# A change to a kernel

A Trainium2 kernel in raw Bass. Each change is traced through the code before it is run; then its result is given, and at the end why.

## The inputs

From the reference program:

~~~python
D_MODEL = 1024
BATCH = 1
SEQ = 512
DEPTH = 2
N_MIXERS = 2
N_LRU = (DEPTH + 1) // 2
N_FOX = DEPTH // 2
D_RNN = D_MODEL
LRU_BLOCKS = 16
LRU_BLOCK_DIM = D_RNN // LRU_BLOCKS
CONV_WIDTH = 4
LRU_C = 8.0
N_HEADS = 16
HEAD_DIM = D_MODEL // N_HEADS
Q_BLOCK = 128
D_FF = 4 * D_MODEL
EPS = 1e-6
NEG_INF = -1e30
N_A = DEPTH // 2
N_B = DEPTH - N_A
HEAD_DIM_2 = 64
N_HEADS_2 = D_MODEL // HEAD_DIM_2
N_META = 16
BLOCK = 128
PAD = BLOCK - N_META
D_DECAY_LORA = max(32, int(round(1.8 * D_MODEL ** 0.5 / 32)) * 32)
D_AAA_LORA = max(32, int(round(1.8 * D_MODEL ** 0.5 / 32)) * 32)
D_MV_LORA = max(32, int(round(1.3 * D_MODEL ** 0.5 / 32)) * 32)
D_GATE_LORA = max(32, int(round(0.6 * D_MODEL ** 0.8 / 32)) * 32)
D_FF_2 = int(math.ceil(8 * D_MODEL / 3 / 256)) * 256
CONV_WIDTH_2 = 3
GN_EPS = 64e-5
RMS_EPS = 1e-6
_drawn_inputs = setup_inputs
def setup_inputs(seed=0):
    out = dict(first_inputs(seed))
    for name, value in second_inputs(seed + 1).items():
        if name != "x":
            out[name + "_2"] = value
    return out
def setup_inputs(seed=0):
    import zlib
    import numpy as np
    out = dict(_drawn_inputs(seed))
    spreads = {}
    factors = {'mix_norm': 3.589,
     'lru_b_r': 4.889,
     'lru_b_i': 3.22,
     'fox_q_gain': 8.0,
     'fox_k_gain': 8.0,
     'norm_mix_g_2': 5.287,
     'norm_ffn_g_2': 5.079,
     'ffn_conv_b_2': 24.083,
     'rw_w1_2': 8.0,
     'rw_w2_2': 8.0,
     'rw_a0_2': 4.724,
     'rw_a1_2': 4.767,
     'rw_a2_2': 4.781,
     'rw_lnx_g_2': 64.0,
     'rw_lnx_b_2': 64.0,
     'kv_norm_g_2': 29.882,
     'final_norm_g_2': 8.089,
     'rw_kk_2': 2.825}
    for name, (base, spread) in spreads.items():
        noise = np.random.default_rng([zlib.crc32(name.encode()), seed]).standard_normal(out[name].shape)
        drawn = base * np.exp(spread * noise) if base else spread * noise
        out[name] = __import__('jax').numpy.asarray(drawn.astype(out[name].dtype))
    for name, factor in factors.items():
        out[name] = (out[name] * factor).astype(out[name].dtype)
    return out
~~~

## The kernel

This version passes the check below. Parts that the changes do not touch are left out, as marked.

~~~python
from contextlib import ExitStack
import concourse.bass as bass
from concourse import mybir
F32 = mybir.dt.float32
ALU = mybir.AluOpType
ACT = mybir.ActivationFunctionType
AX = mybir.AxisListType.X
P = 128
D = 1024
KT = D // P
SEQ = 512
META = 16
TOK = SEQ + META
HEADS = 16
HD = 64
# ... lines 16 to 22 left out
NCH = (TOK + CH - 1) // CH
STOP = None
RING = 4
KC = 11
GW = 256
NB = 4
class Psum:
    def __init__(self):
        self.readers = []
        self.base = {}
    def add(self, name, readers):
        self.base[name] = len(self.readers)
        self.readers += readers
    def read_out(self, g):
        return sum(r == self.readers[g] for r in self.readers[:g + 1])
class Weights:
    def __init__(self):
        self.units = []
        self.base = {}
    def add(self, name, units):
        self.base[name] = len(self.units)
        self.units += units
    def landed(self, u):
        return 16 * sum(len(self.units[v][0]) for v in range(u % RING, u + 1, RING))
# ... lines 47 to 50 left out
def plan_product(k, name, src, cols, readers, kc=None):
# ... lines 52 to 54 left out
    groups = []
# ... lines 56 to 59 left out
    if isinstance(readers, str):
        readers = [readers] * nt
# ... lines 62 to 68 left out
    units, done = [], k.psum.base[name]
    for n, (c, w) in enumerate(groups):
        if norm and n == 1:
            done += 1
        for k0 in range(0, nk, kc):
            nkk = min(kc, nk - k0)
            copies = []
            full = min(rows - k0 * P, nkk * P) // P
# ... lines 77 to 81 left out
            last = k0 + nkk == nk
# ... lines 83 to 90 left out
    k.products[name] = (rows, nk, kc, groups)
# ... lines 92 to 94 left out
def product(pe, k, name, rhs, ready, after=None, width=None):
    rows, nk, kc, groups = k.products[name]
    g = k.psum.base[name]
    u = k.weights.base[name]
    first = True
    for c, w in groups:
        nt = tiles(w)
        for k0 in range(0, nk, kc):
            nkk = min(kc, nk - k0)
            pe.wait_ge(k.w_landed[u % RING], k.weights.landed(u))
            slot = k.ring[:, u % RING]
            for j in range(nt):
# ... lines 107 to 110 left out
                for kk in range(nkk):
                    kt = k0 + kk
# ... lines 113 to 119 left out
                if k0 + nkk == nk:
                    mm.then_inc(k.full, 1)
# ... lines 122 to 128 left out
        first = False
        if after:
            after(g)
def take(pe, k, g):
    if g >= NB:
        o = g - NB
        pe.wait_ge(k.read[k.psum.readers[o]], k.psum.read_out(o))
def filled(eng, k, g):
    eng.wait_ge(k.full, g + 1)
def was_read(eng, k, g):
    if isinstance(g, tuple):
        eng.wait_ge(*g)
        return
    eng.wait_ge(k.read[k.psum.readers[g]], k.psum.read_out(g))
def freed(k, g, ins):
    ins.then_inc(k.read[k.psum.readers[g]], 1)
ONE, TWO, SEVEN, SIX, FOUR, FIVE, THREE = range(7)
class Steps:
    def __init__(self, sem, base):
        self.sem, self.base = sem, base
    def wait(self, eng, n):
        eng.wait_ge(self.sem, self.base + n)
def weight_steps(k, groups):
    k.n_weight_sums += 4 * groups
    return Steps(k.weight_summed, k.n_weight_sums - 4 * groups)
def input_steps(k, n):
    k.n_input_sums += n
    return Steps(k.input_summed, k.n_input_sums - n)
def plan_seven(k, name, src, pairs, row0=0, nk=None, s1_apart=True):
    nk = nk or tiles(src.shape[0])
    norm, k.norm_due = k.norm_due, None
    one = ["act"] + ["dve"] * 6
    k.psum.add(name, one[:2])
    if norm:
        k.psum.add(norm, ["act"])
    k.psum.readers += one[2:] + one * (len(pairs) - 1)
    whole = nk <= KT
    k.sevens[name] = (pairs, nk, whole, norm)
    rows = src[row0 * P:(row0 + nk) * P, :]
    units = []
    for n, (c1, c2) in enumerate(pairs):
        def until(i):
            return ("full", seventh(k, name, n, i) + 1)
        if whole:
            for c, i in ((c1, SIX), (c2, FOUR)):
                units.append(([(0, P, 0, nk, GW, rows[:, c:c + GW].rearrange("(t p) n -> p t n", p=P))], until(i)))
        else:
            for c, odd, i in ((c1, 0, SIX if s1_apart else FIVE), (c1, 1, SIX), (c2, 0, SEVEN), (c2, 1, FOUR)):
                half = rows[:, c:c + GW].rearrange("(t q p) n -> q p t n", q=2, p=P)[odd]
                units.append(([(0, P, 0, nk // 2, GW, half)], until(i)))
    k.weights.add(name, units)
    return norm
def seventh(k, name, n, i):
    return k.psum.base[name] + 7 * n + i + (1 if k.sevens[name][3] and (n or i >= SEVEN) else 0)
def weight_blocks(k, name, n):
    pairs, nk, whole, norm = k.sevens[name]
    u = k.weights.base[name]
    if whole:
        a, b = (k.ring[:, (u + 2 * n + i) % RING] for i in range(2))
        return a[:, 0:nk:2, :], a[:, 1:nk:2, :], b[:, 0:nk:2, :], b[:, 1:nk:2, :]
    return [k.ring[:, (u + 4 * n + i) % RING, 0:nk // 2, :] for i in range(4)]
def block_landed(eng, k, name, n, block):
# ... lines 191 to 206 stand in the diff
            if i in (ONE, TWO):
                block_landed(pe, k, name, n, i)
            if i == SEVEN:
                summed.wait(pe, 4 * n + 1)
            if i == SIX:
                summed.wait(pe, 4 * n + 4)
            take(pe, k, seventh(k, name, n, i))
        todo = [ONE, TWO, SEVEN, SIX, FOUR, FIVE, THREE]
        if n == 0:
            todo = todo[2:]
            begin(ONE)
            begin(TWO)
            for kk in range(half):
                for i in (ONE, TWO):
                    ready(i, kk)
                    for j in range(2):
                        mm = multiply(i, j, kk)
                    if kk == half - 1:
                        mm.then_inc(k.full, 1)
            if norm:
                sum_squares(pe, k, norm)
        for i in todo:
            begin(i)
            for j in range(2):
                for kk in range(half):
                    if n == 0 and j == 0:
                        ready(i, kk)
                    mm = multiply(i, j, kk)
# ... lines 235 to 251 stand in the diff
        summed.wait(dve, N + 2)
        dve.tensor_tensor(s4, a12, s2, ALU.subtract).then_inc(summed.sem, 1)
        if s1 is None:
            filled(dve, k, seventh(k, name, n, ONE))
        dve.tensor_tensor(a11 if s1 is None else s1, s2, a11, ALU.add).then_inc(summed.sem, 1)
def in_place(X, T, a, b, hw):
    return T[3][:, a:b, :] if len(T) > 3 else X[:, 2 * a:2 * b:2, hw:2 * hw]
def input_sums(dve, X, T, a, b, hw, parts, done, which=(0, 1, 2, 3)):
    b11, b12 = X[:, 2 * a:2 * b:2, 0:hw], X[:, 2 * a:2 * b:2, hw:2 * hw]
    b21, b22 = X[:, 2 * a + 1:2 * b:2, 0:hw], X[:, 2 * a + 1:2 * b:2, hw:2 * hw]
    t1, t2, t4 = (t[:, a:b, :] for t in T[:3])
    t3 = in_place(X, T, a, b, hw)
    for i in which:
        if i:
            parts.wait(dve, done + min(i, 2))
        o, x, y, op = ((t3, b22, b12, ALU.subtract), (t2, t3, b11, ALU.add), (t4, t2, b21, ALU.subtract),
                       (t1, b22, t2, ALU.subtract))[i]
        dve.tensor_tensor(o, x, y, op).then_inc(parts.sem, 1)
NEEDS = {SEVEN: 1, SIX: 2, FOUR: 3, FIVE: 4}
def keep_first(act, k, name, n, t, hw):
    g = seventh(k, name, n, ONE)
    filled(act, k, g)
    if n:
        was_read(act, k, seventh(k, name, n - 1, THREE))
    freed(k, g, act.copy(t, k.pp[g % NB][:, :, 0:hw]))
def combine(dve, k, name, n, t, u, hw, add, before=None, middle=None, late=None):
    before = before or (lambda e, q, w: None)
    def bank(i):
        g = seventh(k, name, n, i)
        filled(dve, k, g)
        return g, k.pp[g % NB][:, :, 0:hw]
    was_read(dve, k, seventh(k, name, n, ONE))
    before(dve, (0, 0), t)
    g, y = bank(TWO)
    add(dve, (0, 0), t, y, ALU.add, g)
    g, y = bank(SEVEN)
    freed(k, g, dve.tensor_tensor(u, t, y, ALU.add))
    was_read(dve, k, g)
    g, y = bank(SIX)
    link(dve, k, dve.tensor_tensor(u, u, y, ALU.add))
    freed(k, g, dve.tensor_tensor(t, t, y, ALU.add))
    was_read(dve, k, g)
    before(dve, (1, 0), u)
    before(dve, (1, 1), u)
    g, y = bank(FOUR)
    add(dve, (1, 0), u, y, ALU.subtract, g)
    g, y = bank(FIVE)
    add(dve, (1, 1), u, y, ALU.add, None)
    freed(k, g, dve.tensor_tensor(t, t, y, ALU.add))
    was_read(dve, k, g)
    if middle:
        middle(dve)
    if late:
        late(dve)
    before(dve, (0, 1), t)
    g, y = bank(THREE)
    add(dve, (0, 1), t, y, ALU.add, g)
def halves(ap):
    return ap.rearrange("p (h n) -> p h n", h=2)
def build(nc, A, out):
    k = K()
    k.nc = nc
    k.A = A
    k.out = out
    k.psum, k.weights, k.products, k.n_used = Psum(), Weights(), {}, 0
    with ExitStack() as ctx:
        def sb(name, shape):
            return ctx.enter_context(nc.sbuf_tensor(name, shape, F32))
        def sem(name):
            return ctx.enter_context(nc.semaphore(name))
        k.sem = sem
        k.pp = [ctx.enter_context(nc.psum_tensor(f"pp{i}", [P, 2, 512], F32)) for i in range(NB)]
# ... lines 324 to 331 left out
        k.small = sb("small", [P, 64])
# ... lines 333 to 339 left out
        k.ring = k.arena[:, 0:RING * KC * GW].rearrange("p (s t n) -> p s t n", s=RING, t=KC)
# ... lines 341 to 344 left out
        def work(at, *shape):
            n = 1
            for s in shape:
                n *= s
            assert at + n <= k.NW, (at, n, k.NW)
            v = k.arena[:, k.w0 + at:k.w0 + at + n]
            if len(shape) == 2:
                v = v.rearrange("p (a b) -> p a b", a=shape[0])
            if len(shape) == 3:
                v = v.rearrange("p (a b c) -> p a b c", a=shape[0], b=shape[1])
            return v
        k.work = work
        k.w_landed = [sem(f"w_landed{i}") for i in range(RING)]
        k.used = sem("w_used")
        k.full = sem("psum_full")
# ... lines 360 to 378 left out
        def _(sp):
# ... lines 380 to 387 left out
        def _(pool):
# ... lines 389 to 394 left out
        def _(pe):
# ... lines 396 to 399 left out
        def _(act):
# ... lines 401 to 406 left out
        def _(dve):
# ... lines 408 to 411 left out
def link(dve, k, ins):
    k.n_step += 1
    ins.then_inc(k.step, 1)
# ... lines 415 to 443 left out
def plan_params(k):
    at, k.col, copies = 0, {}, []
    for name, ap in param_rows(k.A):
        n = ap.shape[0] // P
        k.col[name] = at
        done = 0
# ... lines 450 to 467 left out
def load_rows(eng, k, first):
    for c in k.param_copies:
        if (c[0] == 0) != first:
            continue
        landed = k.rows_landed if first else k.rest_landed
        if len(c) == 4:
            t, r, m, src = c
            eng.dma_start(k.prow[r:r + m, t, :], src).then_inc(landed, 16)
        else:
            t, r, m, src, h = c
            eng.dma_start(k.prow[r:r + 1, t, h * HD:(h + 1) * HD], src).then_inc(landed, 16)
# ... lines 479 to 482 left out
def load_later_inputs(sp, k):
# ... lines 484 to 489 left out
    sp.dma_start(k.small[0:HEADS, 48:49], k.A["fox_b_f"].rearrange("a n -> n a")).then_inc(k.rest_landed, 16)
def load_weights(sp, k, first, last):
    for u in range(first, last):
        copies, _ = k.weights.units[u]
        if u in k.hold:
            sp.wait_ge(k.hold[u][0], k.hold[u][1])
        if u >= RING:
            what, value = k.weights.units[u - RING][1]
            sp.wait_ge(k.full if what == "full" else k.used, value)
        for p0, p1, t0, t1, w, src in copies:
            sp.dma_start(k.ring[p0:p1, u % RING, t0:t1, 0:w], src).then_inc(k.w_landed[u % RING], 16)
def make_constants(pool, k):
# ... lines 502 to 508 left out
    pool.memset(k.small[:, 40:41], EPS).then_inc(k.made, 1)
    pool.memset(k.small[:, 41:42], GN_EPS).then_inc(k.made, 1)
# ... lines 511 to 540 left out
        def keep(at, op, base, pattern, row, fill=0.0):
# ... lines 542 to 560 left out
def stage_turn_inputs(k):
# ... lines 562 to 565 left out
    def pe(e):
        e.wait_ge(k.made, MADE)
        e.wait_ge(k.rows_landed, 16 * sum(c[0] == 0 for c in k.param_copies))
        e.transpose(k.pp[gp % NB][:, 0, 0:P], k.prow[:, 0, :], k.ident[:, :]).then_inc(k.full, 1)
        e.wait_ge(k.loaded, 16 * 5)
        for f in range(KT):
# ... lines 572 to 575 left out
            mm.then_inc(k.full, 1)
# ... lines 577 to 580 left out
        mm.then_inc(k.full, 1)
# ... lines 582 to 595 left out
def turn_other_rows(pe, k):
# ... lines 597 to 601 left out
    mm.then_inc(k.full, 1)
def sum_squares(pe, k, name):
    n, hw = k.norms[name]
# ... lines 605 to 612 left out
    mm.then_inc(k.full, 1)
def turn_roots(pe, k, name, spans, tail=False):
# ... lines 615 to 622 left out
    mm.then_inc(k.full, 1)
def keep_roots(dve, k, name, spans, tail=False):
# ... lines 625 to 629 left out
    full = [t for t, (a, b) in enumerate(spans) if b - a == P]
# ... lines 631 to 639 left out
def root(act, k, name):
    g, hw = k.psum.base[name], k.norms[name][1]
    filled(act, k, g)
    freed(k, g, act.activation(halves(k.rs[:, 0:2 * hw]), k.pp[g % NB][:, :, 0:hw], ACT.Sqrt, bias=k.small[:, 40:41],
                               scale=1.0 / D))
def stage_scale(k, gains, t0, outs=None, square=False, late=False, last=False):
# ... lines 646 to 650 left out
    hw = W // 2
    k.norms[name] = (n, hw)
    k.norm_due = name
    src = k.x_before = list(k.x_ready)
# ... lines 655 to 657 left out
    def scale(e, f):
        was_read(e, k, src[f])
        for gain, o, ready in zip(gains, outs, (k.h_ready, k.kvn_ready)):
            e.tensor_scalar(o[:, f, t0:TOK], k.x[:, f, t0:TOK], pcol(k, gain, f), None, ALU.mult).then_inc(ready, 1)
# ... lines 662 to 693 left out
def h_tile(k, t0, src=None):
    src = src if src is not None else k.h[:, :, 1:TOK + 1]
    hw = (TOK - t0) // 2
    return lambda kt, h: src[:, kt, t0 + h * hw:t0 + (h + 1) * hw]
def h_wait(pe, k, base):
    return lambda kt: pe.wait_ge(k.h_ready, base + kt + 1)
def residual(k, name, t0, scaled=False):
    g = k.psum.base[name]
    hw = (TOK - t0) // 2
# ... lines 703 to 723 left out
def plan_pairs(k, name, scaled):
    k.x_name, k.x_ready = name, []
    for n in range(2):
        second = (k.x_written, k.n_x + 1)
        first = (k.x_written, k.n_x + 2) if scaled else seventh(k, name, n, THREE)
# ... lines 729 to 732 left out
def residual_adds(k, name, n, t0, hw, product=None, last=True):
    def quarter(q):
# ... lines 735 to 744 left out
    def add(e, q, w, y, op, g):
        x = quarter(q)
        ins = e.tensor_tensor(x, x, y, op)
        if g is None:
            ins.then_inc(k.x_written, 1)
        else:
            freed(k, g, ins)
        then(e, q)
    def add_scaled(e, q, w, y, op, g):
        x = quarter(q)
        ins = e.tensor_tensor(product, w, y, op)
# ... lines 756 to 761 left out
        ins = e.tensor_tensor(x, x, product, ALU.add)
        if last and q[1]:
            ins.then_inc(k.x_written, 1)
# ... lines 765 to 770 left out
def stage_lru(k):
    t0, hw = META, SEQ // 2
# ... lines 773 to 779 left out
    KH = KT // 2
    T_ = [k.ring[:, 0:KH, KT + i, 0:hw] for i in range(3)]
    S_ = [k.work(i * KH * GW, KH, GW) for i in range(3)]
# ... lines 783 to 786 left out
    xb, xc, r, i, T, gate = k.xb, k.xc, k.lr, k.li, k.lT, k.lgate
    made, lam_s, conv, ix_s, ta, m2_s, ms_s, gelu, y_s = (k.sem("lru_" + n) for n in (
# ... lines 789 to 794 left out
    def pe(e):
# ... lines 796 to 798 left out
        for f in range(KT):
            e.wait_ge(conv, f + 1)
            for j in range(2):
# ... lines 802 to 806 left out
                mm.then_inc(k.full, 1)
        product(e, k, "lru_gate", h_tile(k, t0), lambda kt: None)
        def ready_out(i, kk):
            if i in (ONE, TWO):
                e.wait_ge(y_s, 2 * kk + i + 1)
            elif i in NEEDS:
                oin_s.wait(e, 4 * kk + NEEDS[i])
        product_seven(e, k, "lru_out", gate, S_, T_, hw, ready_out, osum_s)
    def act(e):
# ... lines 816 to 818 left out
        e.activation(le, la, ACT.Exp, scale=-1.0).then_inc(lam_s, 1)
# ... lines 820 to 832 left out
        for f in range(KT):
            e.activation(T[:, f, :], r[:, f, :], ACT.Tanh, scale=nc8[:, f:f + 1]).then_inc(ta, 1)
            e.wait_ge(ix_s, f + 1)
            e.activation(xc[:, f, :], r[:, f, :], ACT.Exp, scale=c16[:, f:f + 1]).then_inc(ta, 1)
            e.wait_ge(ta, 3 * f + 2)
            e.activation(r[:, f, :], r[:, f, :], ACT.Exp, scale=c8[:, f:f + 1]).then_inc(ta, 1)
        for f in range(KT):
            e.wait_ge(m2_s, f + 1)
            e.activation(T[:, f, :], T[:, f, :], ACT.Sqrt).then_inc(ms_s, 1)
# ... lines 842 to 847 left out
    def dve(e):
# ... lines 849 to 880 left out
        for f in range(KT):
            e.wait_ge(ta, 3 * f + 3)
            e.scalar_tensor_tensor(T[:, f, :], xc[:, f, :], 1.0, T[:, f, :], ALU.add, ALU.mult).then_inc(m2_s, 1)
# ... lines 884 to 893 left out
        for part in range(2):
            weight_sums(e, k, "lru_out", 0, S_, osum_s, part)
        gated(KT - 1)
        for n in range(2):
            before, add = residual_adds(k, "lru_out", n, t0, hw)
            combine(e, k, "lru_out", n, to, uo, hw, add, before,
                    middle=(lambda e: weight_sums(e, k, "lru_out", 1, S_, osum_s, 0)) if n == 0 else None,
                    late=(lambda e: weight_sums(e, k, "lru_out", 1, S_, osum_s, 1)) if n == 0 else None)
# ... lines 902 to 909 left out
def stage_mlp(k, l):
    t0, hw = META, SEQ // 2
# ... lines 912 to 917 left out
    NU, KU, KD = FF // (2 * GW), KT // 2, NF // 4
    hid = k.work(0, NF, SEQ)
    at = NF * SEQ
# ... lines 921 to 926 left out
    X = k.h[:, :, 1 + t0:1 + TOK]
    hid_a, hid_b = hid[:, 0:NF // 2, :], hid[:, NF // 2:NF, :]
    made, squared, relu = (k.sem(f"mlp{l}_" + n) for n in ("up_ready", "squared", "relu_ready"))
# ... lines 930 to 933 left out
    def pe(e):
        def ready(i, kk):
            if i in (ONE, TWO):
                e.wait_ge(k.h_ready, hb + 2 * kk + i + 1)
            elif i in NEEDS:
                tu_s.wait(e, 4 * kk + NEEDS[i])
        def ready_a(i, kk):
            if i in (ONE, TWO):
                e.wait_ge(squared, kk + 1)
            elif i in NEEDS:
                td_s.wait(e, 4 * kk + NEEDS[i])
        def ready_b(i, kk):
            if i in (ONE, TWO):
                e.wait_ge(squared, NF // 4 + kk + 1)
# ... lines 948 to 968 left out
    def dve(e):
        def up_add(n):
            def add(e, q, w, y, op, g):
                f = pair_tile(q, n)
                ins = e.tensor_tensor(hid[:, f:f + 2, q[1] * hw:(q[1] + 1) * hw], w, y, op)
                if g is None:
                    ins.then_inc(made, 1)
                else:
                    freed(k, g, ins)
            return add
        for n in range(NU):
            combine(e, k, up, n, t, u, hw, up_add(n),
                    middle=(lambda e: weight_sums(e, k, up, n + 1, Su, up_s, 0)) if n + 1 < NU else None)
# ... lines 982 to 987 left out
        for part in range(2):
# ... lines 989 to 1012 left out
    units, groups = [], list(range(cols[0], cols[1], GW))
    k.psum.add(name, [readers[j % len(readers)] for j in range(n * len(groups))])
    done = k.psum.base[name]
# ... lines 1016 to 1019 left out
    k.products[name] = (groups, spans, n)
def product_tokens(pe, k, name, stationary, ready):
    groups, spans, n = k.products[name]
    g, u = k.psum.base[name], k.weights.base[name]
    for c in groups:
        pe.wait_ge(k.w_landed[u % RING], k.weights.landed(u))
        for j, (a, b) in enumerate(spans):
            if j % 2 == 0:
                take(pe, k, g)
            for kt in range(KT):
                ready(kt)
                mm = pe.matmul(k.pp[g % NB][0:b - a, j % 2, 0:GW], stationary(kt, a, b), k.ring[:, u % RING, kt, 0:GW],
                               start=kt == 0, stop=kt == KT - 1)
            if j % 2 or j == len(spans) - 1:
                mm.then_inc(k.full, 1)
                g += 1
        u += 1
def read_tokens(k, name, eng, me, v, scales):
    groups, spans, n = k.products[name]
    g = k.psum.base[name]
    for c in range(len(groups)):
        for j in range(0, len(spans), 2):
            if k.psum.readers[g] == me:
                filled(eng, k, g)
                for h, (a, b) in enumerate(spans[j:j + 2]):
                    m = b - a
                    o, i, by = v[0:m, j + h, c * GW:(c + 1) * GW], k.pp[g % NB][0:m, h, 0:GW], scales[0:m, j + h:j + h + 1]
                    if me == "act":
                        op = eng.activation(o, i, ACT.Copy, scale=by)
                    else:
                        op = eng.tensor_scalar(o, i, by, None, ALU.mult)
                freed(k, g, op)
            g += 1
def stage_fox(k):
    t0, hw = META, SEQ // 2
    w_in, w_out = k.A["fox_w_in"][0], k.A["fox_w_out"][0]
    hb = k.h_base
    spans = [(META + t * P, META + (t + 1) * P) for t in range(4)]
# ... lines 1058 to 1071 left out
    KH = KT // 2
    NC = 10 * P
    at = 0
# ... lines 1075 to 1097 left out
    T = [k.ring[:, 0:KH, KT + i, 0:hw] for i in range(3)]
# ... lines 1099 to 1103 left out
    X = k.h[:, :, 1 + t0:1 + TOK]
# ... lines 1105 to 1262 left out
            def add(e, quarter, w, y, op, g):
                f = (4 * n + (0 if quarter[0] else 2)) % 8
                out = raw[:, f:f + 2, quarter[1] * hw:(quarter[1] + 1) * hw]
                ins = e.tensor_tensor(out, w, y, op)
                if g is None:
                    link(e, k, ins)
                else:
                    freed(k, g, ins)
                    was_read(e, k, g)
                ins = e.tensor_tensor(out, out, by_token(k, quarter, hw), ALU.mult)
                if quarter[1]:
                    ins.then_inc(scaled_s, 1)
            return add
        def next_weights(n, part):
            def f(e):
                filled(e, k, seventh(k, f"fox_qk{n}", 0, THREE if part else SIX))
                weight_sums(e, k, f"fox_qk{n + 1}", 0, Sq, qsum_s[n + 1], part)
# ... lines 1280 to 1358 left out
def stage_rwkv_project(k):
    hw = TOK // 2
    A = k.A
    NG = D // GW
# ... lines 1363 to 1367 left out
    src = k.x_before = list(k.x_ready)
# ... lines 1369 to 1387 left out
    B = k.psum.base
# ... lines 1389 to 1432 left out
        def ready(i):
            return lambda kt: e.wait_ge(mix_s, KT * i + kt + 1)
# ... lines 1435 to 1466 left out
        for kt in range(KT):
# ... lines 1468 to 1494 left out
    def act(e):
# ... lines 1496 to 1541 left out
        for f in range(KT):
# ... lines 1543 to 1548 left out
            e.activation(spare[2 + j], cums[j], ACT.Exp, scale=DECAY).then_inc(ex_s, 1)
            was_read(e, k, up_tile(1, f))
            e.activation(ms[j], a[:, f, :], ACT.Identity, scale=pcol(k, "rw_ka", f), bias=rest[:, f:f + 1]).then_inc(m_s, 1)
            read(r_tile(f), r[:, f, :])
    def dve(e):
# ... lines 1554 to 1559 left out
        last = [B["rw_k1"] + 4, B[f"rw_v{NG - 1}"] + 2, B["rw_g1"] + 2]
        def mix(i, f):
# ... lines 1562 to 1565 left out
            if 12 <= n < 3 * KT + 12:
                e.wait_ge(k.full, last[(n - 12) // KT])
# ... lines 1568 to 1648 left out
    def pool(e):
# ... lines 1650 to 1654 left out
        for f in range(KT):
            e.wait_ge(h_s, f + 1)
            e.tensor_tensor(xx[:, f, :], k.h[:, f, 0:TOK], h[:, f, :], ALU.subtract).then_inc(xx_s, 1)
    return Stage(pe, act, dve, pool)
LEVEL_COUNT = 5
def stage_rwkv_chunks(k):
    G = KT // 2
    GC = G * CH
    last = NCH - 1
# ... lines 1664 to 1669 left out
    at = 0
# ... lines 1671 to 1697 left out
    def cols(i, f, c, before=0, n=CH):
# ... lines 1699 to 1711 left out
    def narrow(bank, at=0):
# ... lines 1713 to 1719 left out
    def pe(e):
# ... lines 1721 to 1764 left out
        def merge(c, l):
            for g in range(2):
# ... lines 1767 to 1771 left out
                for j in range(G):
                    f = g * G + j
                    for p in range(2):
                        t = (XTw if l else XT0)[rows(p), f, :]
                        q = Qw[rows(p), f, :]
                        turned = l == LEVEL_COUNT - 1
# ... lines 1778 to 1872 left out
    def dve(e):
# ... lines 1874 to 1883 left out
        def first(c):
# ... lines 1885 to 1894 left out
        def turned(c, l):
# ... lines 1896 to 1936 left out
    def act(e):
# ... lines 1938 to 1972 left out
        def join(c):
# ... lines 1974 to 1978 left out
            for p in range(2):
                for i, src in enumerate((K_, B_) if p else (B_, K_)):
                    e.copy(BKs[rows(p), :, i, 0:w], X5[rows(p), src, :, c * CH:c * CH + w]).then_inc(bk_s, 1)
# ... lines 1982 to 2072 left out
def stage_rwkv_out(k):
    hw = TOK // 2
    y, yb, mg = k.rw_s, k.rw_y, k.rw_mg
    NG = D // GW
# ... lines 2077 to 2089 left out
    B = k.psum.base
    sq_s, root_s, y_s = (k.sem("gn_" + n) for n in ("square", "root", "gated"))
    KH = KT // 2
    o_s, t_s = weight_steps(k, 2), input_steps(k, 4 * KH)
    T = [k.work(i * KH * hw, KH, hw) for i in range(3)]
# ... lines 2095 to 2097 left out
    S = [k.work(2 * KT * TOK + i * KH * GW, KH, GW) for i in range(3)]
    gate = k.rw_a
    def pe(e):
        e.wait_ge(k.rw_done[0], k.rw_done[1])
        def total(g, src):
# ... lines 2103 to 2105 left out
            mm.then_inc(k.full, 1)
# ... lines 2107 to 2116 left out
        def ready(i, kk):
            if i in (ONE, TWO):
                e.wait_ge(y_s, 2 * kk + i + 1)
            elif i in NEEDS:
                t_s.wait(e, 4 * kk + NEEDS[i])
        product_seven(e, k, "rw_o", y, S, T, hw, ready, o_s)
    def act(e):
# ... lines 2124 to 2132 left out
        for u in range(NG):
            for f in (2 * u, 2 * u + 1):
# ... lines 2135 to 2138 left out
                freed(k, g, e.activation(halves(rs[:, f % 4, :]), k.pp[g % NB][:, :, 0:hw], ACT.Ln, bias=k.small[:, 41:42],
                                         scale=1.0 / HD))
                was_read(e, k, g)
                e.activation(rs[:, f % 4, :], rs[:, f % 4, :], ACT.Exp, scale=-0.5).then_inc(root_s, 1)
# ... lines 2143 to 2151 left out
    def dve(e):
# ... lines 2153 to 2175 left out
        for n in range(2):
# ... lines 2177 to 2180 left out
            combine(e, k, "rw_o", n, t, u_, hw, add, before,
                    middle=(lambda e: weight_sums(e, k, "rw_o", 1, S, o_s, 0)) if n == 0 else None,
                    late=(lambda e: weight_sums(e, k, "rw_o", 1, S, o_s, 1)) if n == 0 else None)
    plan_pairs(k, "rw_o", False)
    return Stage(pe, act, dve)
def stage_ffn(k, l):
    hw = TOK // 2
    hb = k.h_base
    NF = FF2 // P
    NU = FF2 // GW
# ... lines 2191 to 2195 left out
    at = 0
# ... lines 2197 to 2208 left out
    X = k.h[:, :, 1:TOK + 1]
    pad, second, first, tap, conv, silu, hid_s = (k.sem(f"ffn{l}_" + n) for n in (
# ... lines 2211 to 2220 left out
    def pe(e):
        def ready(i, kk):
            if i in (ONE, TWO):
                e.wait_ge(k.h_ready, hb + 2 * kk + i + 1)
            elif i in NEEDS:
                tu_s.wait(e, 4 * kk + NEEDS[i])
        def ready_down(i, kk):
            if i in (ONE, TWO):
                e.wait_ge(hid_s, 2 * kk + i + 1)
# ... lines 2230 to 2233 left out
    def act(e):
        def taps(n, gate):
            e.wait_ge(second if gate else first, n + 1)
# ... lines 2237 to 2256 left out
    def dve(e):
        e.wait_ge(pad, 1)
        def store(n):
            def add(e, q, w, y, op, g):
                i = slot(n, q[0], 0)
                o = ub[:, i:i + 2, 2 + q[1] * hw:2 + (q[1] + 1) * hw]
                ins = e.tensor_tensor(o, w, y, op)
                if g is None:
                    link(e, k, ins)
                else:
                    freed(k, g, ins)
                    was_read(e, k, g)
                ins = e.tensor_tensor(o, o, by_token(k, q, hw), ALU.mult)
                if q[1]:
                    ins.then_inc(second if q[0] else first, 1)
            return add
        def taps(n, gate):
            for j in range(2):
                i, f = slot(n, gate, j), channel(n, gate, j)
                e.wait_ge(tap, 4 * n + (0 if gate else 2) + j + 1)
                e.wait_ge(second if gate else first, n + 1)
# ... lines 2278 to 2280 left out
        for n in range(NU):
            combine(e, k, up, n, t, u, hw, store(n),
                    middle=(lambda e: weight_sums(e, k, up, n + 1, Su, up_s, 0)) if n + 1 < NU else None)
# ... lines 2284 to 2290 left out
        weight_sums(e, k, down, 0, Sd, down_s, "s2")
        weight_sums(e, k, down, 0, Sd, down_s, 1)
        input_sums(e, hid, Td, 0, KD, hw, td_s, 0, (2, 3))
        for n in range(2):
            before, add = residual_adds(k, down, n, 0, hw)
            combine(e, k, down, n, t, u, hw, add, before)
            if n == 0:
                for part in range(2):
                    weight_sums(e, k, down, 1, Sd, down_s, part)
# ... lines 2300 to 2303 left out
        for n in range(NU):
            for j in range(2):
                e.wait_ge(silu, 2 * n + j + 1)
                e.wait_ge(conv, 4 * n + 2 + j + 1)
                e.tensor_tensor(hid[:, 2 * n + j, :], cv[:, slot(n, True, j), :], cv[:, slot(n, False, j), :],
                                ALU.mult).then_inc(hid_s, 1)
# ... lines 2310 to 2340 stand in the diff
    hw = TOK // 2
    hb = k.h_base
    A = k.A
    spans = [(t * P, min((t + 1) * P, TOK)) for t in range(5)]
    PAIRS = [(2 * n * GW + GW, 2 * n * GW) for n in range(2)]
# ... lines 2346 to 2352 stand in the diff
    kvn = k.kvn
    KH = KT // 2
# ... lines 2355 to 2367 stand in the diff
    ta, ua, product_ = spare
    X = k.h[:, :, 1:TOK + 1]
    wM = k.work(at, 2 * P); at += 2 * P
    sM = k.work(at, 2 * P); at += 2 * P
    ntri = k.work(at, P); at += P
# ... lines 2373 to 2377 left out
    w = k.work(0, 3, NL + NH)
    zl = [k.bank[4], k.bank[5], k.bank[7]]
    zh = [k.pp[i].rearrange("p a b -> p (a b)") for i in range(2)]
    zeroed = k.sem("sb_zeroed")
    tail_s = k.sem("sb_tail_masked")
# ... lines 2383 to 2390 stand in the diff
        input_sums(e, X, T[:3], 0, KH, hw, q_in, 0, (0, 1))
        weight_sums(e, k, "sb_q", 0, S, q_sums, "s2")
        weight_sums(e, k, "sb_q", 0, S, q_sums, 1)
        input_sums(e, X, T[:3], 0, KH, hw, q_in, 0, (2, 3))
    k.first_sums[norm] = first_sums
    z_s, e_s, ln_s, sp_s, part_s, carry_s, tri_s, w_s, o_full, o_s, zm_s, trim_s, wm_s, masked_s = (k.sem("sb_" + n) for n in (
        "scores", "exp_step", "ln_ready", "softplus_ready", "carry_part", "carry_ready", "log_weight_ready",
        "weight_ready", "o_full", "o_read", "meta_scores", "meta_log_weight", "meta_weight",
# ... lines 2399 to 2404 stand in the diff
    def span(t, u):
        n, high = u // 2, u % 2
        return t[:, n, NL:NL + NH] if high else t[:, n, 0:NL]
    def pe(e):
        def ready(base, sem, parts):
            def f(i, kk):
                if i in (ONE, TWO):
                    if sem is not None:
                        e.wait_ge(sem, base + 2 * kk + i + 1)
                else:
                    if i in NEEDS:
                        parts.wait(e, NEEDS[i])
            return f
# ... lines 2418 to 2426 stand in the diff
        e.wait_ge(zeroed, 1)
        LOW = ((0, 0, 16, 272), (256, 1, 128, 272), (400, 2, 256, 272))
        HIGH = ((0, 0, 272, TOK), (256, 1, 272, TOK), (512, 2, 272, TOK), (768, 3, 384, TOK), (912, 4, 512, TOK))
        def score(u, i):
            n, parts = u // 2, HIGH if u % 2 else LOW
# ... lines 2432 to 2434 left out
            mm = e.matmul(zcols(u)[:, c:c + t1 - t0], kT[r, n // 2, key:key + P], q[r, n // 2, t0:t1],
                          start=c % 512 == 0, stop=False, skip_group_check=True)
# ... lines 2437 to 2454 left out
        def less_twice(z, c, t):
            return e.matmul(z[:, c:c + 288].rearrange("p (a n) -> p a n", a=2)[:, :, 128:144], nones[:, :],
                            t.rearrange("p (a n) -> p a n", a=1).to_broadcast([P, 2, 16]), start=False, stop=True,
                            skip_group_check=True)
# ... lines 2459 to 2485 left out
        for p in range(2):
            r = slice(p * HD, (p + 1) * HD)
            for h in range(p, HEADS, 2):
                mm = e.matmul(k.bank[6][0:META, h * META:(h + 1) * META], kT[r, h // 2, 0:META], q[r, h // 2, 0:META],
                              start=h == 0, stop=False, skip_group_check=True)
            mm.then_inc(rows_s, 1)
            e.wait_ge(rows_s, p + 1)
        e.matmul(k.bank[6][0:META, 0:2 * P].rearrange("p (h t) -> p h t", t=META), k.ident[0:META, 0:META],
                 k.mask_lt[0:META, 0:META].rearrange("p (h t) -> p h t", h=1).to_broadcast([META, HEADS, META]),
                 start=False, stop=False, skip_group_check=True).then_inc(zm_s, 1)
# ... lines 2496 to 2498 left out
        e.matmul(k.bank[6][0:META, 0:2 * P], ntri[0:META, 0:META], sM[0:META, :], start=False, stop=True,
                 skip_group_check=True).then_inc(trim_s, 1)
        triangle(0)
        for n in range(HEADS):
            if n + 2 < HEADS:
                two_scores(2 * n + 3)
            elif n + 1 < HEADS:
                e.wait_ge(w_s, 2 * n)
# ... lines 2507 to 2512 stand in the diff
                                  v[0:META, 0, h * HD:(h + 1) * HD], wM[0:META, h * META:(h + 1) * META], start=True, stop=True)
                mm.then_inc(o_full, 1)
            triangle(2 * n + 1)
            if n and n % 2 == 0:
                values(n // 2 - 1)
# ... lines 2518 to 2521 left out
        product_seven(e, k, "sb_out", o, So, To, hw, ready(0, None, o_in), o_sums)
    def act(e):
        for f in range(KT):
            for g in x_written:
                was_read(e, k, g)
            e.activation(kvn[:, f, :], k.x[:, f, :], ACT.Copy, scale=pcol(k, "kv_norm", f)).then_inc(k.kvn_ready, 1)
        keep_first(e, k, "sb_q", 0, ta, hw)
        root(e, k, norm)
        keep_first(e, k, "sb_q", 1, ta, hw)
        was_read(e, k, seventh(k, "sb_q", 1, THREE))
        for n in range(2):
# ... lines 2533 to 2540 stand in the diff
            e.activation(t, t, ACT.Exp, scale=-1.0).then_inc(e_s, 1)
            e.wait_ge(e_s, 2 * i + 2)
            return e.activation(t, t, ACT.Ln, bias=1.0)
        def soft(u):
            n, high = u // 2, u % 2
# ... lines 2546 to 2575 left out
    def dve(e):
        def q_add(n):
            def add(e, quarter, w, y, op, g):
                f, cols = pair_tile(quarter, n), slice(quarter[1] * hw, (quarter[1] + 1) * hw)
                ins = e.tensor_tensor(product_, w, y, op)
                if g is None:
                    link(e, k, ins)
                else:
                    freed(k, g, ins)
                    was_read(e, k, g)
                link(e, k, e.scalar_tensor_tensor(q[:, f:f + 2, cols], product_, HD ** -0.5, by_token(k, quarter, hw),
                                                  ALU.mult, ALU.mult))
            return add
        def k_add(n):
            def add(e, quarter, w, y, op, g):
                f = pair_tile(quarter, n)
                out = kT[:, f:f + 2, quarter[1] * hw:(quarter[1] + 1) * hw]
                ins = e.tensor_tensor(out, w, y, op)
                if g is None:
                    link(e, k, ins)
                else:
                    freed(k, g, ins)
# ... lines 2598 to 2603 stand in the diff
        combine(e, k, "sb_q", 0, ta, ua, hw, q_add(0), middle=lambda e: weight_sums(e, k, "sb_q", 1, S, q_sums, 0),
                late=lambda e: weight_sums(e, k, "sb_q", 1, S, q_sums, 1))
        combine(e, k, "sb_q", 1, ta, ua, hw, q_add(1), middle=lambda e: k_inputs((0, 1, 2)))
        for part in range(2):
            weight_sums(e, k, "sb_k", 0, S, k_sums, part)
        k_inputs((3,))
# ... lines 2610 to 2621 stand in the diff
                z = zcols(u)[:, c:c + m1 - m0]
                m = mask_tail[:, u // 8, :] if c == 912 else k.mask_lt[:, m0:m1]
                e.tensor_tensor(z, z, m, ALU.add).then_inc(masked_s, 1)
        def softplus(u):
            n, high = u // 2, u % 2
            e.wait_ge(ln_s, u + 2)
# ... lines 2628 to 2663 left out
        for n in range(2):
            before_add, add = residual_adds(k, "sb_out", n, 0, hw)
            combine(e, k, "sb_out", n, ta, ua, hw, add, before_add,
                    middle=(lambda e: weight_sums(e, k, "sb_out", 1, So, o_sums, 0)) if n == 0 else None,
                    late=(lambda e: weight_sums(e, k, "sb_out", 1, So, o_sums, 1)) if n == 0 else None)
# ... lines 2669 to 2696 left out
def stage_store(k):
# ... lines 2698 to 2703 left out
    src = list(k.x_ready)
# ... lines 2705 to 2708 left out
    def pe(e):
        if norm:
# ... lines 2711 to 2721 left out
            mm.then_inc(k.full, 1)
        for t in range(4):
# ... lines 2724 to 2732 left out
            mm.then_inc(k.full, 1)
# ... lines 2734 to 2772 left out
    at = 0
# ... lines 2774 to 2800 left out
    k.kvn = k.work(0, KT, TOK)
# ... lines 2802 to 2830 left out
~~~

## The check

Each version is built for the chip and then run in the instruction-level simulator with its race detector on. The run must end, and the outputs must be finite and agree with the reference within bounds. A version can fail by a data race, a semaphore race, a deadlock, NaN or inf, wrong values, a read of memory that it has not written, or a refusal by the build. The simulator fills memory that was never written with NaN and refuses most reads of bytes that still belong to an earlier tile.

## Change 1, to the kernel above

~~~diff
--- before.py
+++ after.py
@@ -191,16 +191,19 @@
     u = k.weights.base[name]
     u += 2 * n + block // 2 if k.sevens[name][2] else 4 * n + block
     eng.wait_ge(k.w_landed[u % RING], k.weights.landed(u))
-def product_seven(pe, k, name, X, S, T, hw, ready, summed):
+def product_seven(pe, k, name, X, S, T, hw, ready, summed, turned=False):
     pairs, nk, whole, norm = k.sevens[name]
     half = nk // 2
     for n in range(len(pairs)):
         a11, a12, a21, a22 = weight_blocks(k, name, n)
-        s1, s2, s4 = S
-        stationary = {ONE: a11, TWO: a12, SEVEN: a21, SIX: s2, FOUR: a22, FIVE: a11 if s1 is None else s1, THREE: s4}
+        s1, s2, s4 = S[:3]
+        stationary = {ONE: a11, TWO: a12, SEVEN: S[3] if len(S) > 3 else a21, SIX: s2, FOUR: a22, FIVE: a11 if s1 is None else s1, THREE: s4}
         moving = {ONE: X[:, 0:nk:2, 0:hw], TWO: X[:, 1:nk:2, 0:hw], SEVEN: in_place(X, T, 0, half, hw), SIX: T[1], FOUR: T[2],
                   FIVE: T[0], THREE: X[:, 1:nk:2, hw:2 * hw]}
         def multiply(i, j, kk):
+            if turned:
+                return pe.matmul(k.pp[seventh(k, name, n, i) % NB][:, j, 0:GW], moving[i][:, kk, j * P:(j + 1) * P],
+                                 stationary[i][:, kk, :], start=kk == 0, stop=kk == half - 1)
             return pe.matmul(k.pp[seventh(k, name, n, i) % NB][:, j, 0:hw], stationary[i][:, kk, j * P:(j + 1) * P],
                              moving[i][:, kk, :], start=kk == 0, stop=kk == half - 1)
         def begin(i):
@@ -235,17 +238,18 @@
             mm.then_inc(k.full, 1)
 def weight_sums(dve, k, name, n, S, summed, part):
     a11, a12, a21, a22 = weight_blocks(k, name, n)
-    s1, s2, s4 = S
+    s1, s2, s4 = S[:3]
+    s3 = S[3] if len(S) > 3 else a21
     N = 4 * n
     if part in (0, "a21"):
         for b in range(4):
             block_landed(dve, k, name, n, b)
-        dve.tensor_tensor(a21, a11, a21, ALU.subtract).then_inc(summed.sem, 1)
+        dve.tensor_tensor(s3, a11, a21, ALU.subtract).then_inc(summed.sem, 1)
     if part in (0, "s2"):
         if n:
             filled(dve, k, seventh(k, name, n - 1, SIX))
         summed.wait(dve, N + 1)
-        dve.tensor_tensor(s2, a22, a21, ALU.subtract).then_inc(summed.sem, 1)
+        dve.tensor_tensor(s2, a22, s3, ALU.subtract).then_inc(summed.sem, 1)
     if part == 1:
         if n:
             filled(dve, k, seventh(k, name, n - 1, THREE))
@@ -2310,31 +2314,18 @@
     plan_pairs(k, down, False)
     return Stage(pe, act, dve, pool)
 TAIL = 32
-def plan_tail(k, name, src, spans, readers):
-    groups = list(range(0, D, GW))
-    k.psum.add(name, readers * (len(groups) - 1))
-    k.psum.add(name + "_tail", ["dve"])
-    k.psum.add(name + "_last", readers)
-    done = k.psum.base[name + "_last"] + 1
-    units = []
-    for c in groups:
-        last = c == groups[-1]
-        units.append(([(0, P, 0, KT, GW, src[:, c:c + GW].rearrange("(t p) n -> p t n", p=P))], ("full", done + last)))
-    k.weights.add(name, units)
-    k.products[name] = (groups[:-1], spans, 2)
-    k.products[name + "_last"] = (groups[-1:], spans, 2)
-    k.weights.base[name + "_last"] = k.weights.base[name] + len(groups) - 1
-def product_tail(pe, k, name, stationary):
-    g, u = k.psum.base[name + "_tail"], k.weights.base[name]
+def product_tail(pe, k, name, first, stationary):
+    g, u = k.psum.base[name], k.weights.base[first]
+    pe.wait_ge(k.w_landed[(u + 2) % RING], k.weights.landed(u + 2))
     pe.wait_ge(k.w_landed[(u + 3) % RING], k.weights.landed(u + 3))
     take(pe, k, g)
     for kt in range(KT):
         for c in range(4):
             mm = pe.matmul(k.pp[g % NB][c * TAIL:(c + 1) * TAIL, 0, 0:GW], stationary(kt, TOK - TAIL, TOK),
-                           k.ring[:, (u + c) % RING, kt, 0:GW], start=kt == 0, stop=kt == KT - 1, skip_group_check=True)
+                           k.ring[:, (u + (1, 0, 3, 2)[c]) % RING, kt, 0:GW], start=kt == 0, stop=kt == KT - 1, skip_group_check=True)
     mm.then_inc(k.full, 1)
 def read_tail(dve, k, name, v, scale):
-    g = k.psum.base[name + "_tail"]
+    g = k.psum.base[name]
     filled(dve, k, g)
     freed(k, g, dve.tensor_scalar(v, k.pp[g % NB][:, 0, 0:GW], scale, None, ALU.mult))
 def stage_stick(k):
@@ -2346,7 +2337,12 @@
     norm = plan_seven(k, "sb_q", A["sb_wq_2"][0], PAIRS)
     plan_seven(k, "sb_k", A["sb_wk_2"], PAIRS)
     k.psum.add("sb_roots", ["dve"])
-    plan_tail(k, "sb_v", A["sb_wv_2"], spans[:4], ["act", "dve"])
+    plan_seven(k, "sb_v0", A["sb_wv_2"], PAIRS[:1])
+    k.psum.add("sb_v_tail", ["dve"])
+    for u in range(2):
+        unit = k.weights.base["sb_v0"] + u
+        k.weights.units[unit] = (k.weights.units[unit][0], ("full", k.psum.base["sb_v_tail"] + 1))
+    plan_seven(k, "sb_v1", A["sb_wv_2"], PAIRS[1:])
     last_tile = len(k.psum.readers)
     plan_seven(k, "sb_out", A["sb_wo_2"][0], PAIRS)
     B = k.psum.base
@@ -2355,13 +2351,15 @@
     KP = 5 * P
     NL, NH = 416, 928
     at = KT * TOK
-    q = k.work(at, KT, TOK); at += KT * 2 * TOK
+    q = k.work(at, KT, TOK); at += KT * TOK
+    Sv = [k.work(at + i * KH * GW, KH, GW) for i in range(4)]; at += KT * TOK
     kT = k.work(at, KT, KP); at += KT * KP
     v = k.work(at, 5, D); at += 5 * D
     o = k.work(at, KT, TOK); at += KT * TOK
     at_v = at - KT * TOK - 5 * D
     S = [k.work(at_v + i * KH * GW, KH, GW) for i in range(3)]
     T = [k.work(at - KT * TOK + i * KH * hw, KH, hw) for i in range(4)]
+    Tv = [k.work(at - KT * TOK + i * KH * hw, KH, 2 * P) for i in range(4)]
     So = [k.work(KT * TOK + 3 * KH * hw + i * KH * GW, KH, GW) for i in range(3)]
     To = [k.work(KT * TOK + i * KH * hw, KH, hw) for i in range(3)]
     spare = [k.arena[:, (i * KC + KT) * GW:(i * KC + KT) * GW + 2 * hw].rearrange("p (j n) -> p j n", j=2) for i in range(3)]
@@ -2383,8 +2381,12 @@
     zh_s = k.sem("sb_later_scores")
     rows_s = k.sem("sb_meta_rows")
     minus_s = k.sem("sb_minus_made")
-    q_sums, k_sums, o_sums = (weight_steps(k, 2) for _ in range(3))
-    q_in, k_in, o_in = (input_steps(k, 4) for _ in range(3))
+    q_sums, k_sums = (weight_steps(k, 2) for _ in range(2))
+    v_sums = [weight_steps(k, 1) for n in range(2)]
+    o_sums = weight_steps(k, 2)
+    q_in, k_in, v_in, o_in = (input_steps(k, 4) for _ in range(4))
+    v_added, v_s = k.sem("sb_v_added"), k.sem("sb_v_scaled")
+    Xv = kvn[:, :, 0:4 * P]
     def first_sums(e):
         weight_sums(e, k, "sb_q", 0, S, q_sums, "a21")
         e.wait_ge(k.h_ready, hb + KT)
@@ -2399,6 +2401,8 @@
         "scores_masked"))
     before = list(k.x_before)
     x_written = list(k.x_ready)
+    def v_col(n, quarter):
+        return (2 * n + (0 if quarter[0] else 1)) * GW
     def zcols(u):
         n, high = u // 2, u % 2
         return zh[n % 2][:, 0:NH] if high else zl[n % 3][:, 0:NL]
@@ -2418,9 +2422,9 @@
         product_seven(e, k, "sb_q", X, S, T[:3], hw, ready(hb, k.h_ready, q_in), q_sums)
         product_seven(e, k, "sb_k", kvn, S, T, hw, ready(0, k.kvn_ready, k_in), k_sums)
         turn_roots(e, k, "sb_roots", spans[:4], tail=True)
-        product_tokens(e, k, "sb_v", lambda kt, a, b: kvn[:, kt, a:b], lambda kt: None)
-        product_tail(e, k, "sb_v", lambda kt, a, b: kvn[:, kt, a:b])
-        product_tokens(e, k, "sb_v_last", lambda kt, a, b: kvn[:, kt, a:b], lambda kt: None)
+        product_seven(e, k, "sb_v0", Xv, Sv, Tv, 2 * P, ready(0, None, v_in), v_sums[0], turned=True)
+        product_tail(e, k, "sb_v_tail", "sb_v0", lambda kt, a, b: kvn[:, kt, a:b])
+        product_seven(e, k, "sb_v1", Xv, Sv, Tv, 2 * P, lambda i, kk: None, v_sums[1], turned=True)
         for g in range(last_tile - NB, last_tile):
             was_read(e, k, g)
         e.wait_ge(minus_s, 3)
@@ -2507,6 +2511,7 @@
                 scores(2 * n + 3)
             if n == 0:
                 e.wait_ge(wm_s, 1)
+                e.wait_ge(v_s, 16)
                 for h in range(HEADS):
                     r = h % 2 * HD
                     mm = e.matmul(k.bank[6][r:r + HD, 2 * P + h // 2 * META:2 * P + (h // 2 + 1) * META],
@@ -2533,8 +2538,17 @@
             keep_first(e, k, "sb_k", n, ta, hw)
         e.wait_ge(zeroed, 1)
         was_read(e, k, B["sb_roots"])
-        read_tokens(k, "sb_v", e, "act", v, k.small[:, 50:55])
-        read_tokens(k, "sb_v_last", e, "act", v[:, :, D - GW:D], k.small[:, 50:55])
+        for n in range(2):
+            was_read(e, k, seventh(k, "sb_v0", 0, THREE) if n else seventh(k, "sb_k", 1, THREE))
+            keep_first(e, k, f"sb_v{n}", 0, ta[:, :, 0:GW], GW)
+            for part, i in (((0, 0), TWO), ((1, 0), FOUR), ((1, 1), None), ((0, 1), THREE)):
+                if i is None:
+                    e.wait_ge(v_added, n + 1)
+                else:
+                    was_read(e, k, seventh(k, f"sb_v{n}", 0, i))
+                for t in (2 * part[1], 2 * part[1] + 1):
+                    tile_ = v[:, t, v_col(n, part):v_col(n, part) + GW]
+                    e.activation(tile_, tile_, ACT.Copy, scale=k.small[:, 50 + t:51 + t]).then_inc(v_s, 1)
         def logs(t, z, i):
             e.activation(t, z, ACT.Abs).then_inc(e_s, 1)
             e.wait_ge(e_s, 2 * i + 1)
@@ -2598,6 +2612,23 @@
                     was_read(e, k, g)
                 e.tensor_tensor(out, out, by_token(k, quarter, hw), ALU.mult)
             return add
+        def v_add(n):
+            def add(e, quarter, w, y, op, g):
+                t, c = 2 * quarter[1], v_col(n, quarter)
+                ins = e.tensor_tensor(v[:, t:t + 2, c:c + GW], w, y, op)
+                if g is None:
+                    ins.then_inc(v_added, 1)
+                else:
+                    freed(k, g, ins)
+            return add
+        def first_v(e):
+            weight_sums(e, k, "sb_v0", 0, Sv, v_sums[0], 0)
+            input_sums(e, Xv, Tv, 0, KH, 2 * P, v_in, 0, (0, 1))
+        def next_v(part):
+            def f(e):
+                filled(e, k, seventh(k, "sb_v0", 0, THREE if part else SIX))
+                weight_sums(e, k, "sb_v1", 0, Sv, v_sums[1], part)
+            return f
         def k_inputs(which):
             e.wait_ge(k.kvn_ready, KT)
             input_sums(e, kvn, T, 0, KH, hw, k_in, 0, which)
@@ -2610,12 +2641,14 @@
         e.wait_ge(zeroed, 1)
         combine(e, k, "sb_k", 0, ta, ua, hw, k_add(0), middle=lambda e: weight_sums(e, k, "sb_k", 1, S, k_sums, 0),
                 late=lambda e: weight_sums(e, k, "sb_k", 1, S, k_sums, 1))
-        combine(e, k, "sb_k", 1, ta, ua, hw, k_add(1))
+        combine(e, k, "sb_k", 1, ta, ua, hw, k_add(1), middle=first_v)
+        weight_sums(e, k, "sb_v0", 0, Sv, v_sums[0], 1)
+        input_sums(e, Xv, Tv, 0, KH, 2 * P, v_in, 0, (2, 3))
         keep_roots(e, k, "sb_roots", spans[:4], tail=True)
         was_read(e, k, B["sb_roots"])
-        read_tokens(k, "sb_v", e, "dve", v, k.small[:, 50:55])
-        read_tail(e, k, "sb_v", v[:, 4, 0:GW], k.small[:, 54:55])
-        read_tokens(k, "sb_v_last", e, "dve", v[:, :, D - GW:D], k.small[:, 50:55])
+        combine(e, k, "sb_v0", 0, ta[:, :, 0:GW], ua[:, :, 0:GW], GW, v_add(0), middle=next_v(0), late=next_v(1))
+        read_tail(e, k, "sb_v_tail", v[:, 4, 0:GW], k.small[:, 54:55])
+        combine(e, k, "sb_v1", 0, ta[:, :, 0:GW], ua[:, :, 0:GW], GW, v_add(1))
         def masks(u):
             e.wait_ge(zh_s if u % 2 else z_s, u // 2 + 1)
             for c, m0, m1 in ((512, 16, P), (768, 0, P), (912, 0, 16)) if u % 2 else ((0, 16, P), (256, 0, P), (400, 0, 16)):
~~~

### Trace

1. The diff, in order.
 - `product_seven` gains `turned`, which swaps the matmul operands and writes `[:, j, 0:GW]`. S may have four entries, the fourth being the SEVEN stationary.
 - `weight_sums` writes `s3` (S[3] or a21) and reads it for s2.
 - `plan_tail` goes. `product_tail` takes `first`, waits on units u+2 and u+3, and indexes the ring by (1,0,3,2).
 - The plan becomes sb_v0, the tail group, sb_v1, with the release of sb_v0's two units replaced.
 - The space reserved for `q` shrinks to KT*TOK and Sv takes the other half; Tv lies over `o`.
 - Semaphores: v_sums, v_in, v_added, v_s.
 - PE, ACT and DVE get the new v code, and PE gets `e.wait_ge(v_s, 16)`.

2. Shapes under `turned`. Xv = kvn[:, :, 0:512], hw = 256. moving[ONE] = X[:, 0:8:2, 0:256], so its [:, kk, j*128:(j+1)*128] is 128x128. stationary[i][:, kk, :] is 256 wide. The output pp[..][:, j, 0:256] holds tokens on partitions and columns free. The product is X^T W per 128-token tile. j takes 0 and 1, each in its own 2 KiB bank of [P, 2, 512], so start flags do not cross. For n == 0 the loop runs kk outside j, still in separate banks. Legal.

3. Algebra. SEVEN uses moving t3 = b22 - b12 and s3 = a11 - a21. The roles of a and b match the untransposed form: a11 = even k-tiles of c1, a12 = odd k-tiles of c1, a21 and a22 those of c2. quarter (0, ·) is c1 and (1, ·) is c2; quarter[1] is the token half. PAIRS[n] = (2nGW+GW, 2nGW), so c1 = (2n+1)GW. v_col(n, (0, .)) = (2n+1)*GW, and (1, .) gives 2n*GW. They agree. Token tiles are t = 2*quarter[1], +1, and v[:, t:t+2, c:c+GW] matches pp's [P, 2, 256].

4. Tail columns. Units of sb_v0: u holds c1 = GW, u+1 holds c2 = 0; sb_v1: u+2 holds 768, u+3 holds 512. Column group c = 0 needs column 0, unit u+1, and (1,0,3,2)[0] = 1. c = 2 needs column 512, unit u+3, index 3. Right. The raw weights must survive: with S[3] present a21 is not overwritten, and Sv has four entries with s1 = Sv[0]. So the ring stays intact. Does sb_v1's base equal u+2? The weights are added consecutively. Yes.

5. Does `product_tail` wait for u and u+1? product_seven sb_v0 already called block_landed on ONE and TWO (block 0 and 1, `block // 2` = 0, so unit u only). DVE waits on all four blocks, and SEVEN waits on summed 1 from DVE, which follows unit u+1's landing. The PE is therefore ordered through the sums semaphore. FOUR reads a22 by the same path.

6. Ring release. sb_v0's units carry ("full", base[sb_v_tail]+1), after the tail's matmuls complete. Do DVE readers of those units finish first? weight_sums of sb_v0 part 1 reads s2, a12 and a11, and SIX on PE waits for the sums, before the tail. Units of sb_v1 use seventh(SIX)+1 and FOUR+1; the tail comes before. a12 and a22 in sb_v1: weight_sums part 1 makes s4 = a12 - s2, summed N+3, and s1, summed N+4; SIX waits 4n+4. So c1's unit, released at SIX, is done with by DVE. FIVE uses s1 from Sv, not a11. FOUR reads a22, released after FOUR. Good. sb_out's units wait on those. `spare` occupies ring slots' t 8..10, outside 0:KT.

7. Sums semaphores. v_sums[n] is weight_steps(k, 1) each, used with n = 0, so N = 0 in each Steps object. Allocation order is v0, v1, then o. The use order on DVE is q, k, v0, v1, o. For input sums: q_in, k_in, v_in, o_in, 4 each; first use order q, k, v, o. Steps of v1 begin at base v_sums[1]; v0's four increments come before. next_v(0) runs as middle in sb_v0's combine, after all of v0's sums. Matches.

8. Does Sv get overwritten by next_v while PE reads? Part 0 writes s3 and s2 after `filled(... SIX)` of v0: SEVEN and SIX done. Part 1 writes s4 and s1 after THREE is filled; FIVE precedes THREE. Closed. In part 0 the v1 units are waited by DVE; the PE can proceed, so no cycle: sb_v1's units (ring u+2, u+3) depend on release of sb_k's last units (u-2, u-1), independent of the tail.

9. Sv occupies the second half of the space formerly reserved for q. The space reserved for q was KT*2*TOK = 8448 words; Sv uses 4*4*256 = 4096 of 4224. Does anything used the second half before? q_add writes q[:, f:f+2, cols], with f up to 6, and cols to TOK: the first half only. Scores read q[r, n//2, t0:t1], n//2 < 8. No visible reader. Users by raw offset: So/To begin at KT*TOK: To is KT*TOK + 3*KH*hw (3168), So at KT*TOK + 3168 through +3072 = 6240, reaching into Sv's area (4224 on). They come after values are done; sb_out's sums follow v1's products. Those offsets overlay q and Sv, and previously only q. The PE's reading of Sv completes long before.

10. Tv lies over `o`, where T sits: slices i*KH*hw with KH*256 width. at - KT*TOK is o's start. T has 4*4*264 = 4224 words = o. Tv[i] is 1024 words from i*1056. v_in writes (0,1) occur in first_v, as middle of combine sb_k 1: after FIVE was read, so `filled` FIVE. T[3] (SEVEN), T[1] (SIX), T[2] (FOUR), T[0] (FIVE). input_sums (0, 1) writes t3 and t2: used by SEVEN, SIX of sb_k pair 1, done when FIVE is filled. Then (2, 3) writes t4 and t1 after combine: FOUR and FIVE done. Good. THREE uses X, kvn. The i = 0 step reads kvn only.

11. Sv, first weight_sums in first_v: writes s3, s2 to bytes that this stage has not used before. `S` overlays at_v, which is o start - 5*D = v's start: S lies over v! S[i] is 1024 words each from v's start: v[:, 0..2, :]. sb_k's THREE reads s4 = S[2], in v[:, 2, :]. v_add's first write is in combine sb_v0, after combine sb_k 1 filled THREE. DVE order and `filled` semaphore cover it. ACT scaling follows.

12. kT: product sb_k. v's bank use: ta, ua. keep_first(sb_v0) writes ta[:, :, 0:GW] after was_read(seventh(sb_k,1,THREE)), DVE's last read of t in sb_k. For v1 it waits v0's THREE. combine waits was_read ONE. But "ua": written by combine, DVE only, with u. In v_add, add(1,1) reads u with no freed, increments v_added; then DVE later writes u in sb_v1 in order. A WAR within DVE; `freed(FIVE)` on the next add is waited. In-order reads precede.

13. ACT's scaling waits. (0,0) after TWO read; (1,0) after FOUR; (1,1) after v_added n+1; (0,1) after THREE. Each freed increment sits on the add instruction. ACT must not block: part TWO read happens before SEVEN on DVE. Counts on k.read["dve"]: readers of sb_v0 are act then six dve. FIVE's freed is on tensor_tensor(t,...), after the (1,1) add. v_s totals 2 groups * 4 parts * 2 = 16, matching `wait_ge(v_s, 16)`. The tail v[:, 4] is not in v_s.

14. Does anything order the tail v and v before PE's later value reads? `for g in range(last_tile - NB, last_tile): was_read` covers the last four groups: FIVE, THREE, SIX, FOUR of v1, all dve; since dve counts are cumulative, the tail's read, earlier on DVE, is covered. v tiles by v_s 16. The ring DVE read of v[0:META, 0] follows that wait; `values` come at n >= 2, later.

15. Is k.small[:, 50:55] ready before ACT? was_read(sb_roots) remains ahead. Order on PE: roots then sb_v0; DVE: first_v, part 1 sums, input sums, keep_roots, then combine. ACT: `e.wait_ge(zeroed, 1)` then roots. `was_read(B["sb_roots"])` counts DVE reads. No circularity: keep_first v0 comes after roots; PE's `take` for groups uses ring of 4.

16. PSUM deadlock check. PE order: sb_k THREE (g), roots g+1, v0 ONE g+2, TWO g+3, SEVEN g+4 ... take(SEVEN) needs sb_k THREE read. take(TWO) of v0 needs sb_k FOUR or FIVE read; DVE reads FIVE before `middle`. SEVEN needs v_sums and v_in 1, made in middle, independent of PE past FIVE. roots is read by keep_roots after sums. Tail: PE take needs an earlier v0 group read (SIX..): DVE reads. DVE next_v(0) in middle waits `filled(SIX)` and sb_v1 landing; next_v(1) waits THREE filled. Those products do not depend on them. But sb_v1's weights: unit u+2 replaces slot of unit u-2, sb_k's c1 n=1, released at SIX+1. Fine.

17. v1's `ready` is a no-op: its moving operands Tv are already made, and v0's SEVEN..FIVE waits covered all four on the same engine. kvn: v0's ONE passes None, covered by sb_k's kvn_ready waits to 8.

18. norm_due in plan_seven("sb_v0"): sb_q consumed it, and sb_k intervenes, so None; the printed seventh offset is 0. plan_seven's `until` closure uses n per iteration and is evaluated at once.

19. Zeroing. `zeroed` fills kT padding and v[:, 4] perhaps; its memset is in unprinted lines. The DVE v_add follows its `zeroed` wait. zl uses bank[4], 5, 7 and zh pp[0:2]; pp[g % NB] holds v groups. PE's last_tile waits protect pp. The tail group's bank: product_tail writes four 32-partition column tiles in one bank from the same rows, as before. 

20. keep_first's `ta[:, :, 0:GW]` in combine: t shape [P, 2, 256], y = pp[..][:, :, 0:256]. Same-engine write of `t` in combine: SEVEN reads t, u written, waited. ACT's (0,1) scaling of v does not touch t.

21. One spot: v scaling on ACT in place after DVE add; any other writer of v tiles 0..3? S in sb_k, done. Does Tv or `o` collide with v? o starts after 5*D. The attention weights' work at 0 overlaps kvn (`w = k.work(0, ...)`, 3*1344 = 4032 < 4224): w is written only after scores, which follow PE's was_read waits, hence after all kvn products.

22. Accounting favours a clean run: the riskiest access is DVE's rewriting of Tv over T while sb_k's matmuls could still read it, closed by `filled` on FIVE before `middle`. Remaining doubt lies in left-out lines on `zeroed`, v's padding and attention's later use of the old second half of q. Forecast: the check is passed.

Verdict before the run: it passes the check (chance of passing: 77 in 100).

### Result

The version passed the check. It also gave the right result on a Trainium2 chip.

## Why change 1 passed

A near version deadlocked:

~~~text
DeadlockException: Deadlock detected!
simulate(): machine quiescent with 28 timeline(s) still parked — deadlock:
  core 0 I-11069: parked on SemWait { wait: SyncWait { sync_type: semaphore, id: 121, ant_name: Some("weights_summed"), wait_mode: sem_ge_imm, wait_value: Some(213), wait_reg: None }, receive_overhead_ns: 12 }
  core 0 I-1196: parked on SemWait { wait: SyncWait { sync_type: semaphore, id: 220, ant_name: Some("sb_softplus_ready"), wait_mode: sem_ge_imm, wait_value: Some(2), wait_reg: None }, receive_overhead_ns: 35 }
[cut]
~~~

From that version to this one:

~~~diff
--- before.py
+++ after.py
@@ -2382,7 +2382,8 @@
     rows_s = k.sem("sb_meta_rows")
     minus_s = k.sem("sb_minus_made")
-    q_sums, k_sums, o_sums = (weight_steps(k, 2) for _ in range(3))
+    q_sums, k_sums = (weight_steps(k, 2) for _ in range(2))
+    v_sums = [weight_steps(k, 1) for n in range(2)]
+    o_sums = weight_steps(k, 2)
     q_in, k_in, v_in, o_in = (input_steps(k, 4) for _ in range(4))
-    v_sums = [weight_steps(k, 1) for n in range(2)]
     v_added, v_s = k.sem("sb_v_added"), k.sem("sb_v_scaled")
     Xv = kvn[:, :, 0:4 * P]
~~~

It holds because every `Steps` object from `weight_steps` counts on one cumulative semaphore, `k.weight_summed`, with its base fixed by the order of the `weight_steps` calls. That order must match DVE's execution order. DVE runs the sums as q, k, v0, v1, o. The passing lines allocate `q_sums, k_sums`, then `v_sums`, then `o_sums = weight_steps(k, 2)`, so each base equals the count already reached.

The near version allocated `o_sums` before `v_sums`. Its two groups reserve 8 increments that come only after v. sb_v0's base was therefore 8 too high. `weight_sums` part 0 increments once for `s3`, then `summed.wait(dve, N + 1)` asks for base + 1, which is 8 beyond the count. PE's `summed.wait(pe, 4 * n + 1)` before SEVEN asks for the same value.

The message fits: `weights_summed` is awaited at 213 = 4·53 + 1. With base 212, the count after k is 204 and stops at 205. The message does not name the engine of I-11069; likely it is DVE or PE. The wait on `sb_softplus_ready` is likely downstream, since scores and softplus follow v.

The rule comes from the code, and the message confirms it. The simulator and the chip run both passed this version; the near version on a chip is not run.

The trace in hindsight. The forecast was right. Step 7 decided it: allocation "v0, v1, then o" against use order q, k, v0, v1, o. The near version fails exactly where that match is lost, although step 22 named the rewriting of Tv over T as the riskiest access.

Step 14 is false in "The ring DVE read of v[0:META, 0]": that operand is read by PE's `e.matmul` after `e.wait_ge(v_s, 16)`; the order it claims stands.

Recounted and standing: 8448, 4096 of 4224, 3168 and 6240, 16 increments of `v_s`, the bank order in step 16.

Steps 9, 19 and 21 rested partly on left-out lines: users of the old second half of `q`, the zeroing, the writing of `w`. The result settles these doubts for the tested run.

To carry over. When a change adds a stage whose waits use bases handed out from one cumulative semaphore, check that the allocation calls stand in the order in which the engine will make the increments.
